# A change to a kernel

A Trainium2 kernel in Tile. Each change is traced through the code before it is run; then its result is given, and at the end why.

## The inputs

From the reference program:

~~~python
D_MODEL = 1024
BATCH = 1
SEQ = 1024
DEPTH = 1
DILATED_PATTERNS = ((128, 1), (512, 4), (2048, 16))
N_GROUPS = len(DILATED_PATTERNS)
HEADS_PER_GROUP = 4
N_HEADS_A = N_GROUPS * HEADS_PER_GROUP
HEAD_DIM = 128
QKV_WIDTH = N_HEADS_A * HEAD_DIM
ATTN_OUT = HEADS_PER_GROUP * HEAD_DIM
CONV_DIM = D_MODEL
CONV_WIDTH = 31
D_FF = 2816
FFN_CONV_WIDTH = 3
N_BUCKETS = 32
MAX_DISTANCE = 2048
IN_WIDTH = 3 * QKV_WIDTH + 2 * CONV_DIM + 2 * D_MODEL
RMS_EPS = 1e-6
LN_EPS = 1e-5
NEG_INF = -1e30
kernel_name = "hybrid_dilated_attn_conformer_convffn"
_drawn_inputs = setup_inputs
def setup_inputs(seed: int = 0) -> dict:
    key = jax.random.key(seed)
    ks = jax.random.split(key, 24)
    f32 = jnp.float32
    nrm = lambda k, shape, scale: jax.random.normal(k, shape, f32) * scale
    gain = lambda k, shape: 1.0 + 0.05 * jax.random.normal(k, shape, f32)
    return {
        "x": jax.random.normal(ks[0], (BATCH, SEQ, D_MODEL), f32),
        "w_in": nrm(ks[1], (DEPTH, D_MODEL, IN_WIDTH), D_MODEL ** -0.5),
        "b_gate": nrm(ks[2], (DEPTH, 2 * D_MODEL), 0.02),
        "rel_bias": nrm(ks[3], (N_BUCKETS, N_HEADS_A), 0.5),
        "w_attn_out": nrm(ks[4], (DEPTH, ATTN_OUT, D_MODEL), ATTN_OUT ** -0.5),
        "conv_dw_w": nrm(ks[5], (DEPTH, CONV_WIDTH, CONV_DIM), CONV_WIDTH ** -0.5),
        "conv_dw_b": nrm(ks[6], (DEPTH, CONV_DIM), 0.02),
        "conv_ln_g": gain(ks[7], (DEPTH, CONV_DIM)),
        "conv_ln_b": nrm(ks[8], (DEPTH, CONV_DIM), 0.02),
        "conv_pw_w": nrm(ks[9], (DEPTH, CONV_DIM, D_MODEL), CONV_DIM ** -0.5),
        "w_out": nrm(ks[10], (DEPTH, D_MODEL, D_MODEL), D_MODEL ** -0.5),
        "norm_mix_pre": gain(ks[11], (DEPTH, D_MODEL)),
        "norm_mix_post": gain(ks[12], (DEPTH, D_MODEL)),
        "norm_ffn_pre": gain(ks[13], (DEPTH, D_MODEL)),
        "norm_ffn_post": gain(ks[14], (DEPTH, D_MODEL)),
        "w_up": nrm(ks[15], (DEPTH, D_MODEL, 2 * D_FF), D_MODEL ** -0.5),
        "ffn_conv_w": nrm(ks[16], (DEPTH, FFN_CONV_WIDTH, 2 * D_FF), FFN_CONV_WIDTH ** -0.5),
        "ffn_conv_b": nrm(ks[17], (DEPTH, 2 * D_FF), 0.02),
        "w_down": nrm(ks[18], (DEPTH, D_FF, D_MODEL), D_FF ** -0.5),
    }
def setup_inputs(seed=0):
    import zlib
    import numpy as np
    out = dict(_drawn_inputs(seed))
    spreads = {}
    factors = {'b_gate': 8.0, 'conv_ln_b': 3.492, 'ffn_conv_b': 3.476}
    for name, (base, spread) in spreads.items():
        noise = np.random.default_rng([zlib.crc32(name.encode()), seed]).standard_normal(out[name].shape)
        drawn = base * np.exp(spread * noise) if base else spread * noise
        out[name] = __import__('jax').numpy.asarray(drawn.astype(out[name].dtype))
    for name, factor in factors.items():
        out[name] = (out[name] * factor).astype(out[name].dtype)
    return out
~~~

## The kernel

This version passes the check below. Parts that the changes do not touch are left out, as marked.

~~~python
import math
from contextlib import ExitStack
import numpy as np
import concourse.bass as bass
import concourse.tile as tile
from concourse import mybir
from concourse.masks import make_identity
from concourse._compat import with_exitstack
F32 = mybir.dt.float32
F32R = mybir.dt.float32r
I32 = mybir.dt.int32
AF = mybir.ActivationFunctionType
ALU = mybir.AluOpType
AX = mybir.AxisListType
P = 128
S = 1024
D = 1024
KC = D // P
NT = S // P
NH = 4
HD = 128
DFF = 2816
NF = DFF // P
TAPS = 31
RMS_EPS = 1e-6
# ... lines 26 to 32 left out
BCOLS = 1024
# ... lines 34 to 39 left out
    sel = np.zeros((33, BCOLS), np.float32)
    sel[32] = MASK
# ... lines 42 to 57 left out
        first = n == 0 if g == 0 else n % 2 == 0 if g == 1 else True
# ... lines 59 to 64 left out
def trunk_kernel(ctx: ExitStack, tc: tile.TileContext, a, out):
    nc = tc.nc
    PSUM = bass.MemoryType.PSUM
    const = ctx.enter_context(tc.tile_pool(name="const", bufs=1))
    wpool = ctx.enter_context(tc.tile_pool(name="wpool", bufs=1))
    dpool = ctx.enter_context(tc.tile_pool(name="dpool", bufs=32))
    psum = ctx.enter_context(tc.tile_pool(name="psum", bufs=1, space=PSUM))
    dram = ctx.enter_context(tc.tile_pool(name="dram", bufs=1, space=bass.MemoryType.DRAM))
    def pp_tile():
        return psum.tile([P, S], F32, tag="pp", name="pp", bufs=2)
    banks = [0]
    def ps_tile(shape=(P, 512), tag=None):
        if tag is None:
            tag = ("ps", "pt", "ps", "po")[banks[0] % 4]
            banks[0] += 1
        return psum.tile(list(shape), F32, tag=tag, name=tag, bufs=2 if tag == "ps" else 1)
    n_tiles = [0]
    def dt(dtype=F32, shape=(P, S)):
        n_tiles[0] += 1
        return dpool.tile(list(shape), dtype, tag="d", name=f"d{n_tiles[0]}", uniquify=True)
    def f(ap):
        return ap.bitcast(F32)
    ident = const.tile([P, P], F32, name="ident")
    make_identity(nc, ident)
    mix_g = const.tile([P, KC], F32, name="mix_g")
    ffn_g = const.tile([P, KC], F32, name="ffn_g")
    conv_w = const.tile([P, KC, TAPS], F32, name="conv_w")
    conv_b = const.tile([P, KC], F32, name="conv_b")
    gate_b = const.tile([P, 2 * KC], F32, name="gate_b")
# ... lines 94 to 105 stand in the diff
        t = pool.tile([P, n], F32, tag=f"{tag}t", name=f"{tag}t", bufs=2)
        nc.vector.tensor_scalar(h, ss, scale, eps, op0=ALU.mult, op1=ALU.add)
        nc.vector.tensor_scalar(t.bitcast(I32), h.bitcast(I32), 1, None, op0=ALU.logical_shift_right)
        nc.vector.tensor_scalar(y.bitcast(I32), t.bitcast(I32), -1.0, float(0x5F3759DF - (1 << 31)),
                                op0=ALU.mult, op1=ALU.add)
        nc.vector.tensor_scalar(h, h, 0.5, None, op0=ALU.mult)
        for _ in range(3):
            if n == 1:
                nc.vector.scalar_tensor_tensor(t, y, h, y, op0=ALU.mult, op1=ALU.mult)
            else:
                nc.vector.tensor_mul(t, y, y)
                nc.vector.tensor_mul(t, t, h)
            nc.vector.scalar_tensor_tensor(y, t, 1.5, y, op0=ALU.subtract, op1=ALU.mult)
        return y
    def transposed(rows, parts, gain, tag=None):
        n = len(rows)
        for k in range(KC):
            pt = ps_tile((P, n, P), tag)
            for t in range(n):
                nc.tensor.transpose(pt[:, t, :], rows[t][:, k * P:(k + 1) * P], ident)
            pt = pt.rearrange("p a b -> p (a b)")
            hi, lo = parts(k)
            nc.scalar.activation(hi, pt, AF.Copy, scale=gain[:, k:k + 1])
            nc.vector.scalar_tensor_tensor(lo, pt, gain[:, k:k + 1], f(hi), op0=ALU.mult, op1=ALU.subtract)
    def split(raw, shape, pool, tag, bufs):
        hi = pool.tile(list(shape), F32R, tag=f"{tag}h", name=f"{tag}h", bufs=bufs)
        lo = pool.tile(list(shape), F32R, tag=f"{tag}l", name=f"{tag}l", bufs=bufs)
        nc.scalar.copy(hi, raw)
        nc.vector.tensor_sub(lo, raw, f(hi))
        return hi, lo
    def load_pair(src, groups):
        res = []
        for g in range(groups):
            raw = wpool.tile([P, 2, 256], F32, tag="wr", name="wr", bufs=3)
            nc.sync.dma_start(raw, src[g])
            res.append(split(raw, (P, 2, 256), wpool, "w", 7))
        return res
    def load_v(g, k):
        raw = wpool.tile([P, NH * HD], F32, tag="wr", name="wr", bufs=3)
        nc.sync.dma_start(raw, a["w_v"][g, k])
        return split(raw, (P, NH * HD), wpool, "w", 7)
    def mm3(ps, lh, ll, rh, rl, first, last):
        nc.tensor.matmul(ps, lh, rh, start=first, stop=False)
        nc.tensor.matmul(ps, lh, rl, start=False, stop=False)
        nc.tensor.matmul(ps, ll, rh, start=False, stop=last)
    def project(w, c, x, ps, halves=(0, 1)):
        nk = 2 * len(w)
        cs = slice(c * P, c * P + P)
        for h in halves:
            for k in range(nk):
# ... lines 156 to 243 stand in the diff
                r = 4 if g == 1 else 8
                return ap.rearrange("p (i r) -> p r i", r=r)
            def blocks(ap, g):
                if g == 0:
                    return ap
                r = 4 if g == 1 else 8
                return ap.rearrange("p (r i) -> p r i", r=r)
            def values_of(g):
                vt = [dt(F32R, (P, NH, 2, HD)) for _ in range(NT)]
                st = 1 if g == 0 else 4 if g == 1 else 8
# ... lines 254 to 260 stand in the diff
                            ps = pv[t4 // 2][:, (t4 % 2) * 512:(t4 % 2) * 512 + 512]
                            sl = slice(o, o + (P - 1) * st + 1, st)
                            nc.tensor.matmul(ps, hTh[k][:, sl], wh, start=k == 0, stop=False)
                            nc.tensor.matmul(ps, hTh[k][:, sl], wl, start=False, stop=False)
                            nc.tensor.matmul(ps, hTl[k][:, sl], wh, start=False, stop=k == KC - 1)
                    for t4 in range(4):
                        src = pv[t4 // 2][:, (t4 % 2) * 512:(t4 % 2) * 512 + 512].rearrange("p (j c) -> p j c", c=HD)
                        dst = vt[half * 4 + t4]
                        nc.scalar.copy(dst[:, :, 0, :], src)
                        nc.vector.tensor_sub(dst[:, :, 1, :], src, f(dst[:, :, 0, :]))
                return vt
            def head(g, j, vt, n_out):
                bt = att.tile([P, 256], F32, tag="bias", name="bias", bufs=2)
# ... lines 274 to 280 left out
                qh, ql, kh, kl = (dt(F32R) for _ in range(4))
# ... lines 282 to 291 left out
            def core(g, j, bt, qk, vt):
# ... lines 293 to 298 left out
                    ps = ps_tile((P, 2, 256), "ps")
# ... lines 300 to 319 left out
                    pt = ps_tile((P, 4, P), "pt")
# ... lines 321 to 326 left out
                    po = ps_tile((P, 2, 2 * HD), "po")
# ... lines 328 to 339 left out
                def spill():
                    for scr, src in ((oscr, ost), (mscr, ml)):
# ... lines 342 to 344 left out
                        elif g == 1:
                            dst = scr.rearrange("(n q r) g j e -> q r n g j e", n=2, r=4)
                            for r in range(4):
                                nc.gpsimd.dma_start(dst[:, r, :, g, j, :], src[:, 2 * r:2 * r + 2, :])
                        else:
                            dst = scr.rearrange("(q b) g j e -> q b g j e", b=8)[:, :, g, j, :]
                            nc.gpsimd.dma_start(dst, src)
                ps = [scores(st) for st in steps[:2]]
                pe = softmax(steps[0], ps[0])
                for i, st in enumerate(steps):
                    if i + 2 < len(steps):
                        ps.append(scores(steps[i + 2]))
# ... lines 357 to 382 stand in the diff
            nc.scalar.dma_start(ln_g, a["ln_g"])
            nc.scalar.dma_start(ln_b, a["ln_b"])
            def nat_tile():
                return mid.tile([P, S], F32, tag="nat", name="nat", bufs=5)
            mls = mid.tile([P, NT, 3, NH, 2], F32, name="mls")
            beta = mid.tile([P, NT, 3, NH], F32, name="beta")
            wsum = mid.tile([P, NT, NH], F32, name="wsum")
# ... lines 390 to 405 left out
            def merge(n):
                if not aTh:
                    aTh.extend(dt(F32R) for _ in range(NH))
                    aTl.extend(dt(F32R) for _ in range(NH))
                ld = mid.tile([P, 3, NH, HD], F32, tag="ld", name="ld", bufs=2)
                nc.sync.dma_start(ld, oscr[n * P:(n + 1) * P])
                for g in range(3):
                    nc.vector.tensor_mul(ld[:, g], ld[:, g], beta[:, n, g].unsqueeze(2).to_broadcast((P, NH, HD)))
                nc.vector.tensor_add(ld[:, 0], ld[:, 0], ld[:, 1])
                nc.vector.tensor_add(ld[:, 0], ld[:, 0], ld[:, 2])
                pt = ps_tile((P, 4, P))
                for j in range(NH):
                    nc.tensor.transpose(pt[:, j, :], ld[:, 0, j, :], ident)
                cs = slice(n * P, (n + 1) * P)
                for j in range(NH):
# ... lines 421 to 431 stand in the diff
                for t in range(4 * h, 4 * h + 4):
                    x = nat_tile()
                    nc.sync.dma_start(x, convn[t * P:(t + 1) * P, :])
                    st = mid.tile([P, 2, 6], F32, tag="st", name="st", bufs=2)
# ... lines 436 to 439 left out
                    r = rsqrt_of(mv[:, 1:2], 1.0, LN_EPS, mid, "ln")
                    nc.vector.tensor_scalar(x, x, mv[:, 0:1], r, op0=ALU.subtract, op1=ALU.mult)
                    nat.append(x)
                for k in range(KC):
                    pt = ps_tile((P, 4, P))
# ... lines 445 to 447 left out
                    nc.scalar.activation(s, pt.rearrange("p a b -> p (a b)"), AF.Silu,
                                         scale=ln_g[:, k:k + 1], bias=ln_b[:, k:k + 1])
# ... lines 450 to 481 left out
        h2T, X = {}, {}
        tok = ctx.enter_context(tc.tile_pool(name="tok", bufs=1))
        def u_tile():
            return tok.tile([P, S], F32, tag="u", name="u", bufs=6)
        with tc.tile_pool(name="res", bufs=1) as res:
# ... lines 487 to 491 left out
                    raw = wpool.tile([P, 512], F32, tag="wr", name="wr", bufs=3)
# ... lines 493 to 502 left out
            for h in range(2):
                h2 = []
                for t in range(4):
# ... lines 506 to 515 left out
                    ss = res.tile([P, 4], F32, tag="ss", name="ss", bufs=2)
                    cols = [slice(q * 512, q * 512 + 512) for q in range(2)]
                    if T < NT - 1:
# ... lines 519 to 521 left out
                        po = oc
# ... lines 523 to 526 left out
                    for q, cs in enumerate(cols):
                        nc.vector.scalar_tensor_tensor(y[:, cs], po[:, cs], r, post[:, cs], op0=ALU.mult, op1=ALU.mult)
                        nc.vector.tensor_add(xr[:, cs], y[:, cs], xr[:, cs])
                        nc.scalar.activation(y[:, cs], xr[:, cs], AF.Square, accum_out=ss[:, 2 + q:3 + q])
                    nc.gpsimd.dma_start(x2s[T * P:(T + 1) * P, :], xr)
                    nc.vector.tensor_add(ss[:, 2:3], ss[:, 2:3], ss[:, 3:4])
                    r2 = rsqrt_of(ss[:, 2:3], 1.0 / D, RMS_EPS, res, "rp")
                    nc.vector.tensor_scalar(y, xr, r2, None, op0=ALU.mult)
                    h2.append(y)
                if h == 0:
                    for k in range(KC):
                        h2T[k] = dt(F32R, (P, 2, 512))
                    transposed(h2, lambda k: (h2T[k][:, 0], h2T[k][:, 1]), ffn_g)
        def parts(x):
# ... lines 541 to 550 stand in the diff
                c = k + 4 * n
                for t in range(4):
                    nc.tensor.transpose(pt[:, t, :], h2[t][:, c * P:c * P + P], ident)
                x = wide[k][:, n * 512:(n + 1) * 512]
                nc.scalar.activation(x, pt.rearrange("p a b -> p (a b)"), AF.Copy, scale=ffn_g[:, c:c + 1])
                X[("B12", "B22")[n], k] = parts(x)
        b12 = [w[:, 0:512] for w in wide]
        b22 = [w[:, 512:1024] for w in wide]
        ts = [u_tile() for _ in range(2)]
        ts = [ts[k // 2][:, (k % 2) * 512:(k % 2) * 512 + 512] for k in range(4)]
        for k in range(4):
            nc.vector.tensor_sub(ts[k], b12[k], f(h2T[k][:, 0]))
# ... lines 563 to 574 left out
    with tc.tile_pool(name="ffn", bufs=1) as ffn:
        fscr = dram.tile([NF, P, S], F32, name="fscr")
        uscr = dram.tile([2, 2, P, S], F32, name="uscr")
        def scaled(src, c):
            o = u_tile()
            nc.scalar.activation(o, src, AF.Identity, scale=ffn_w[:, c, 2:3], bias=ffn_b[:, c:c + 1])
            return o
        def taps(o, src, c):
            for k in (1, 0):
                d = 2 - k
                nc.vector.scalar_tensor_tensor(o[:, d:], src[:, :S - d], ffn_w[:, c, k:k + 1], o[:, d:],
                                               op0=ALU.mult, op1=ALU.add)
        def raw_tile(early=False):
            if early:
# ... lines 589 to 606 stand in the diff
            for h in range(2):
                for n, j in enumerate(js):
                    if n == 0:
                        both = pp_tile()
                        pss = [both[:, 0:512], both[:, 512:1024]]
                    else:
                        pss = [ps_tile(tag=tag) for tag in (("ps", "ps"), ("pt", "po"))[h]]
                    for c, ps in enumerate(pss):
                        for kh in range(2):
                            key = j, 2 * c + kh
                            if h == 0 or key not in kept:
                                w = wsplit(quadrant(*key))
                                if len(kept) < 7:
# ... lines 620 to 626 stand in the diff
                for c in range(2):
                    nc.gpsimd.dma_start(uscr[j, c], us[j, c])
        def plain_out(j):
            o = []
            for c in range(2):
                u = u_tile()
                nc.gpsimd.dma_start(u, uscr[j, c])
                o.append(scaled(u, c * NF + j))
                taps(o[c], u, c * NF + j)
# ... lines 636 to 678 stand in the diff
                self.ov = scaled(self.val, NF + self.j)
            def taps_gate(self):
                taps(self.og, self.gate, self.j)
            def gelu(self):
                nc.scalar.activation(self.og, self.og, AF.Gelu_apprx_tanh)
            def taps_val(self):
                taps(self.ov, self.val, NF + self.j)
            def join(self):
# ... lines 687 to 709 stand in the diff
        def finish(T, banks):
            xr = u_tile()
            nc.sync.dma_start(xr, x2s[T * P:(T + 1) * P, :])
            o = u_tile()
            nc.scalar.copy(o[:, cols[0]], banks[0])
            nc.vector.tensor_copy(o[:, cols[1]], banks[1])
            ss = ffn.tile([P, 2], F32, tag="ss", name="ss", bufs=2)
            for q, cs in enumerate(cols):
                sq = ffn.tile([P, 512], F32, tag="ws", name="sq", bufs=4)
                nc.scalar.activation(sq, o[:, cs], AF.Square, accum_out=ss[:, q:q + 1])
                nc.vector.tensor_mul(o[:, cs], o[:, cs], post[:, cs])
# ... lines 721 to 725 left out
        def down(h, late=3):
            wide = [pp_tile() for _ in range(2)]
            banks = [[w[:, cs] for cs in cols] for w in wide]
            banks += [[ps_tile(tag="ps") for _ in range(2)], [ps_tile(tag=tag) for tag in ("pt", "po")]]
            def load(k):
                ft = dt(F32R, (P, 2, 512))
                nc.gpsimd.dma_start(f(ft[:, 1]), fscr[k][:, h * 512:(h + 1) * 512])
                nc.scalar.copy(ft[:, 0], f(ft[:, 1]))
                nc.vector.tensor_sub(ft[:, 1], f(ft[:, 1]), f(ft[:, 0]))
                w = []
                for cs in cols:
                    raw = raw_tile()
                    nc.sync.dma_start(raw, a["w_down"][k * P:(k + 1) * P, cs])
                    w.append(wsplit(raw))
                return ft, w
# ... lines 741 to 758 left out
def _pairs(w, cols):
    K, N = w.shape
    blk = w.reshape(K // 256, 2, P, N // P, P)
    out = []
    for c0, c1 in cols:
        out.append(np.stack([blk[:, :, :, c0], blk[:, :, :, c1]], axis=3).transpose(0, 2, 1, 3, 4))
    return np.ascontiguousarray(np.stack(out).reshape(len(cols), K // 256, P, 2, 256))
def _quads(w, cols):
    blk = w.reshape(2, 4, P, w.shape[1] // P, P)
    out = [blk[:, :, :, c].transpose(0, 2, 1, 3).reshape(2, P, 512) for pair in cols for c in pair]
    return np.ascontiguousarray(np.stack(out).reshape(len(cols), 4, P, 512))
_OUT = ((1, S, D), "float32")
def _layout(i):
    w_in = i["w_in"][0]
    b = {"v": 24, "c_val": 36, "c_gate": 44, "g_a": 52, "g_c": 60}
    def vec(v):
        return np.ascontiguousarray(v.reshape(-1, P).T)
    two = [(2 * m, 2 * m + 1) for m in range(4)]
    return {
        "x": i["x"][0],
# ... lines 779 to 788 stand in the diff
        "w_up": _quads(i["w_up"][0], [(j, NF + j) for j in range(NF)]),
        "w_down": i["w_down"][0],
        "gate_b": vec(i["b_gate"][0]),
        "conv_w": np.ascontiguousarray(i["conv_dw_w"][0].reshape(TAPS, KC, P).transpose(2, 1, 0)),
        "conv_b": vec(i["conv_dw_b"][0]), "ln_g": vec(i["conv_ln_g"][0]), "ln_b": vec(i["conv_ln_b"][0]),
        "ffn_w": np.ascontiguousarray(i["ffn_conv_w"][0].reshape(3, 2 * NF, P).transpose(2, 1, 0)),
        "ffn_b": vec(i["ffn_conv_b"][0]),
    }
def kernel(**inputs):
    import concourse.bacc as bacc
    from concourse.bass_utils import run_bass_kernel_spmd
# ... lines 800 to 810 left out
~~~

## The check

Each version is built for the chip and then run in the instruction-level simulator with its race detector on. The run must end, and the outputs must be finite and agree with the reference within bounds. A version can fail by a data race, a semaphore race, a deadlock, NaN or inf, wrong values, a read of memory that it has not written, or a refusal by the build. The simulator fills memory that was never written with NaN and refuses most reads of bytes that still belong to an earlier tile. Tile gives a tile its slot at its first write; tiles of one tag take their slots in the order in which the code first writes them, while other ready work may be reordered; a deadlock over slots is found when the kernel is built. The race detector takes semaphore waits and drains, with what follows from them, as order. Queue order serves between TensorE's matmuls and transposes, except in the row-tile case below; on another engine it does not order a compute instruction's write after an earlier compute instruction's read, whatever the distance. It also counts as data races, when nothing orders them, two engines on one PSUM bank and 32-partition quadrant, reads included; two matmuls from different row tiles of one tiling mode into one bank and quadrant; and two Pool instructions in which different Q7 cores both read or both write the same 16 partitions, the cores being counted from each operand's start partition. A wait on an engine's compute instruction covers its earlier compute instructions. Most reads of SBUF or PSUM bytes last written under another tensor's name are refused, padding included.

## Change 1, to the kernel above

~~~diff
--- before.py
+++ after.py
@@ -94,12 +94,12 @@
     ffn_w = const.tile([P, 2 * NF, 3], F32, name="ffn_w")
     ffn_b = const.tile([P, 2 * NF], F32, name="ffn_b")
     def small_loads():
-        nc.scalar.dma_start(ffn_g, a["ffn_g"])
-        nc.scalar.dma_start(conv_w, a["conv_w"])
-        nc.scalar.dma_start(conv_b, a["conv_b"])
-        nc.scalar.dma_start(gate_b, a["gate_b"])
-        nc.scalar.dma_start(ffn_w, a["ffn_w"])
-        nc.scalar.dma_start(ffn_b, a["ffn_b"])
+        nc.gpsimd.dma_start(ffn_g, a["ffn_g"])
+        nc.gpsimd.dma_start(conv_w, a["conv_w"])
+        nc.gpsimd.dma_start(conv_b, a["conv_b"])
+        nc.gpsimd.dma_start(gate_b, a["gate_b"])
+        nc.gpsimd.dma_start(ffn_w, a["ffn_w"])
+        nc.gpsimd.dma_start(ffn_b, a["ffn_b"])
     def rsqrt_of(ss, scale, eps, pool, tag, n=1):
         h = pool.tile([P, n], F32, tag=f"{tag}h", name=f"{tag}h", bufs=2)
         y = pool.tile([P, n], F32, tag=f"{tag}y", name=f"{tag}y", bufs=2)
@@ -156,88 +156,266 @@
                 wh, wl = w[k // 2]
                 xh, xl = x(k, h)
                 mm3(ps[:, h * 512:h * 512 + 512], wh[:, k % 2, cs], wl[:, k % 2, cs], xh, xl, k == 0, k == nk - 1)
+    def wsplit(raw):
+        return split(raw, (P, 512), wpool, "w", 7)
+    WEIGHT = {"P1": "a11", "P2": "a12", "P3": "s4", "P4": "a22", "P5": "s1", "P6": "s2", "P7": "s3"}
+    OPERAND = {"P1": "B11", "P2": "B21", "P3": "B22", "P4": "T4", "P5": "T1", "P6": "T2", "P7": "T3"}
+    AT = {"P1": 2, "P5": 4, "P2": 7, "P6": 8, "P7": 10, "P3": 12, "P4": 13}
+    RAWS = ("a11", "a12", "a21", "a22")
+    AHEAD = 5
+    LO, HI = slice(0, 512), slice(512, 1024)
+    def product(ps, w, X, x, first, last, open_=False):
+        for k in range(4):
+            cs = slice(k * P, k * P + P)
+            xh, xl = X[x, k]
+            for n, (wp, xp) in enumerate(((w[0], xh), (w[0], xl), (w[1], xh))):
+                nc.tensor.matmul(ps, wp[:, cs], xp, start=first and k == 0 and n == 0,
+                                 stop=last and k == 3 and n == 2, skip_group_check=open_)
+    class Seven:
+        raws = {}
+        def __init__(self, src, X, j):
+            self.src, self.X, self.j = src, X, j
+            self.t = {}
+        def load(self, name, q):
+            self.t[name] = self.raws[name]()
+            nc.sync.dma_start(self.t[name], self.src[q])
+        def sum_(self, name, op, a, b):
+            self.t[name] = self.sum_tile()
+            getattr(nc.gpsimd, op)(self.t[name], self.t[a], self.t[b])
+        def split(self, p):
+            self.t[p] = wsplit(self.t[WEIGHT[p]])
+        def multiply(self, p):
+            if p == "P1":
+                self.b1, self.b2 = [ps_tile(tag=tag) for tag in (("ps", "ps"), ("pt", "po"))[self.n % 2]]
+            b = self.b1 if p in ("P1", "P2", "P3") else self.b2
+            product(b, self.t[p], self.X, OPERAND[p], p in ("P1", "P5"), False, True)
+        def take(self, p):
+            if p == "P5":
+                self.gate = self.out_tile()
+                nc.scalar.copy(self.gate[:, HI], self.b2)
+                nc.scalar.copy(self.b2, self.b1)
+            elif p == "P2":
+                nc.scalar.copy(self.gate[:, LO], self.b1)
+            elif p == "P6":
+                nc.scalar.copy(self.b1, self.b2)
+            elif p == "P7":
+                self.val = self.out_tile()
+                nc.vector.tensor_add(self.val[:, HI], self.b2, self.gate[:, HI])
+            elif p == "P3":
+                nc.vector.tensor_add(self.gate[:, HI], self.b1, self.gate[:, HI])
+            elif p == "P4":
+                nc.scalar.copy(self.val[:, LO], self.b2)
+        def steps(self):
+            yield from ((AT[p], 0, lambda p=p: self.multiply(p)) for p in AT)
+            yield from ((AT[p] - AHEAD, 2, lambda p=p: self.split(p)) for p in AT)
+            yield from ((AT[p], 5, lambda p=p: self.take(p)) for p in AT)
+            for at, name, q in ((-5, "a21", 2), (-5, "a22", 3), (-5, "a11", 0), (0, "a12", 1), (5, "a22", 3)):
+                yield at, 1, lambda name=name, q=q: self.load(name, q)
+            for at, *args in ((-3, "s1", "tensor_add", "a21", "a22"), (-2, "s3", "tensor_sub", "a11", "a21"),
+                              (-1, "s2", "tensor_sub", "s1", "a11"), (3, "s4", "tensor_sub", "a12", "s2")):
+                yield at, 3, lambda args=args: self.sum_(*args)
+            for at, what in self.after():
+                yield at, 4, what
+    def weave(pairs, sum_tile, extra=()):
+        todo = list((at, rank, -1, what) for at, rank, what in extra)
+        for n, pair in enumerate(pairs):
+            pair.n, pair.sum_tile = n, sum_tile
+            todo += [(7 * n + at, rank, n, what) for at, rank, what in pair.steps()]
+        with tc.manual_schedule():
+            for *_, what in sorted(todo, key=lambda x: x[:3]):
+                what()
     with ExitStack() as mix:
         hTh, hTl = [], []
         def full(xh, xl):
             return lambda k, h: (xh[k][:, h * 512:h * 512 + 512], xl[k][:, h * 512:h * 512 + 512])
         h_in = full(hTh, hTl)
-        with tc.tile_pool(name="xs", bufs=1) as xs:
-            xt = [dt() for _ in range(NT)]
-            for i in range(NT):
-                nc.sync.dma_start(xt[i], a["x"][i * P:(i + 1) * P, :])
-            nc.scalar.dma_start(mix_g, a["mix_g"])
-            hTh += [dt(F32R) for _ in range(KC)]
-            hTl += [dt(F32R) for _ in range(KC)]
-            first_w = None
-            for T0, n in ((0, 1), (1, 3), (4, 4)):
-                rows = xt[T0:T0 + n]
-                ss = xs.tile([P, 4], F32, tag="ss", name="ss", bufs=2)
-                for t in range(n):
-                    sq = xs.tile([P, D], F32, tag="sq", name="sq", bufs=2)
-                    nc.scalar.activation(sq, rows[t], AF.Square, accum_out=ss[:, t:t + 1])
-                r = rsqrt_of(ss[:, :n], 1.0 / D, RMS_EPS, xs, f"rx{n}", n)
-                for t in range(n):
-                    if n == 4 and t == 3:
-                        nc.scalar.mul(rows[t], rows[t], r[:, t:t + 1])
-                    else:
-                        nc.vector.tensor_scalar(rows[t], rows[t], r[:, t:t + 1], None, op0=ALU.mult)
-                ts = slice(T0 * P, (T0 + n) * P)
-                transposed(rows, lambda k: (hTh[k][:, ts], hTl[k][:, ts]), mix_g)
-                if not first_w:
-                    first_w = [load_v(0, k) for k in range(4)]
-            small_loads()
         convn = dram.tile([S, D], F32, name="convn")
         oscr = dram.tile([S, 3, NH, HD], F32, name="oscr")
         mscr = dram.tile([S, 3, NH, 2], F32, name="mscr")
         sigc = dram.tile([KC, P, S], F32, name="sigc")
         vscr = dram.tile([12, BCOLS], F32, name="vscr")
         bscr = dram.tile([12, P, BW[0]], F32, name="bscr")
+        cinscr = dram.tile([KC, P, S], F32, name="cinscr")
+        def conv_taps(m, cin, acc):
+            yield lambda: nc.vector.tensor_scalar(acc, cin[:, 0:S], conv_w[:, m, 0:1], conv_b[:, m:m + 1],
+                                                  op0=ALU.mult, op1=ALU.add)
+            for k in range(1, TAPS):
+                yield lambda k=k: nc.vector.scalar_tensor_tensor(acc, cin[:, k:k + S], conv_w[:, m, k:k + 1], acc,
+                                                                 op0=ALU.mult, op1=ALU.add)
+        def conv_half(nat, acc, q, tag=None):
+            pt = ps_tile((P, 4, P), "pt") if tag is None else pp_tile()[:, 0:512].rearrange("p (a b) -> p a b", b=P)
+            for k in range(4):
+                nc.tensor.transpose(pt[:, k, :], acc[:, (4 * q + k) * P:(4 * q + k + 1) * P], ident)
+            nc.scalar.copy(nat[:, q * 512:(q + 1) * 512], pt.rearrange("p a b -> p (a b)"))
+        def conv_store(m, nat):
+            nc.gpsimd.dma_start(
+                convn.rearrange("(n p) (m c) -> p n m c", p=P, c=P)[:, :, m, :],
+                nat[:, 0:S].rearrange("p (n c) -> p n c", c=P))
+        with tc.tile_pool(name="pre", bufs=1) as pre:
+            def raw_tile():
+                return pre.tile([P, 512], F32, tag="wq", name="wq", bufs=2)
+            def early_tile():
+                return wpool.tile([P, 512], F32, tag="wr", name="wr", bufs=3)
+            def u_tile():
+                return pre.tile([P, S], F32, tag="u", name="u", bufs=4)
+            def cin_tile():
+                return pre.tile([P, TAPS - 1 + S], F32, tag="cin", name="cin", bufs=2)
+            xt = [dt() for _ in range(NT)]
+            for i in range(4):
+                nc.sync.dma_start(xt[i], a["x"][i * P:(i + 1) * P, :])
+            nc.scalar.dma_start(mix_g, a["mix_g"])
+            small_loads()
+            hTh += [dt(F32R) for _ in range(KC)]
+            hTl += [dt(F32R) for _ in range(KC)]
+            def norm_rows(T0, n):
+                rows = xt[T0:T0 + n]
+                ss = pre.tile([P, 4], F32, tag="ss", name="ss", bufs=2)
+                for t in range(n):
+                    sq = dt()
+                    nc.scalar.activation(sq, rows[t], AF.Square, accum_out=ss[:, t:t + 1])
+                r = rsqrt_of(ss[:, :n], 1.0 / D, RMS_EPS, pre, f"rx{n}", n)
+                for t in range(n):
+                    if n == 4 and t >= 2:
+                        nc.scalar.mul(rows[t], rows[t], r[:, t:t + 1])
+                    else:
+                        nc.vector.tensor_scalar(rows[t], rows[t], r[:, t:t + 1], None, op0=ALU.mult)
+                return rows
+            for T0, n in ((0, 1), (1, 3)):
+                ts = slice(T0 * P, (T0 + n) * P)
+                transposed(norm_rows(T0, n), lambda k: (hTh[k][:, ts], hTl[k][:, ts]), mix_g)
+            X = {}
+            for k in range(KC):
+                for b, h in (("B11", LO), ("B12", HI)) if k < 4 else (("B21", LO), ("B22", HI)):
+                    X[b, k % 4] = (hTh[k][:, h], hTl[k][:, h])
+            cins = [cin_tile() for _ in range(2)]
+            kept = {}
+            def glu_plain(h):
+                for j in range(2):
+                    if j == 0:
+                        both = pp_tile()
+                        pss = [both[:, LO], both[:, HI]]
+                    else:
+                        pss = [ps_tile(tag=tag) for tag in (("ps", "ps"), ("pt", "po"))[h]]
+                    for c, ps in enumerate(pss):
+                        for kh in range(2):
+                            key = j, 2 * c + kh
+                            if h == 0 or key not in kept:
+                                raw = early_tile()
+                                nc.sync.dma_start(raw, a["w_glu"][key])
+                                w = wsplit(raw)
+                                if len(kept) < 6:
+                                    kept[key] = w
+                            else:
+                                w = kept[key]
+                            product(ps, w, X, ("B11", "B21", "B12", "B22")[2 * h + kh], kh == 0, kh == 1)
+                    cs = slice(TAPS - 1 + h * 512, TAPS - 1 + (h + 1) * 512)
+                    nc.scalar.activation(cins[j][:, cs], pss[0], AF.Sigmoid)
+                    nc.vector.tensor_mul(cins[j][:, cs], pss[1], cins[j][:, cs])
+            for cin in cins:
+                nc.gpsimd.memset(cin[:, 0:TAPS - 1], 0.0)
+            glu_plain(0)
+            for i in range(4, 8):
+                nc.sync.dma_start(xt[i], a["x"][i * P:(i + 1) * P, :])
+            rows = norm_rows(4, 4)
+            def parts(x, hi, lo):
+                nc.scalar.copy(hi, x)
+                nc.vector.tensor_sub(lo, x, f(hi))
+            wide = [u_tile() for _ in range(4)]
+            for k in range(4):
+                for n, tag in enumerate(("pt", "po")):
+                    pt = ps_tile((P, 4, P), tag)
+                    c = k + 4 * n
+                    for t in range(4):
+                        nc.tensor.transpose(pt[:, t, :], rows[t][:, c * P:c * P + P], ident)
+                    x = wide[k][:, n * 512:(n + 1) * 512]
+                    nc.scalar.activation(x, pt.rearrange("p a b -> p (a b)"), AF.Copy, scale=mix_g[:, c:c + 1])
+                    parts(x, hTh[c][:, HI], hTl[c][:, HI])
+            def operand(name, k, x):
+                t = dt(F32R, (P, 2, 512))
+                parts(x, t[:, 0], t[:, 1])
+                X[name, k] = (t[:, 0], t[:, 1])
+            b12 = [w[:, LO] for w in wide]
+            b22 = [w[:, HI] for w in wide]
+            sums = [dt() for _ in range(2)]
+            sums = [sums[k // 2][:, (LO, HI)[k % 2]] for k in range(4)]
+            for k in range(4):
+                nc.vector.tensor_sub(sums[k], b12[k], f(X["B11", k][0]))
+                nc.vector.tensor_sub(sums[k], sums[k], f(X["B11", k][1]))
+                operand("T1", k, sums[k])
+            for k in range(4):
+                nc.vector.tensor_sub(sums[k], b22[k], sums[k])
+                operand("T2", k, sums[k])
+            for k in range(4):
+                nc.gpsimd.tensor_sub(b12[k], b22[k], b12[k])
+                operand("T3", k, b12[k])
+            for k in range(4):
+                nc.vector.tensor_sub(b22[k], f(X["B21", k][0]), sums[k])
+                nc.vector.tensor_add(b22[k], b22[k], f(X["B21", k][1]))
+                operand("T4", k, b22[k])
+            glu_plain(1)
+            class Mix(Seven):
+                raws = {"a11": raw_tile, "a12": raw_tile, "a21": early_tile, "a22": early_tile}
+                out_tile = staticmethod(u_tile)
+            class Glu(Mix):
+                def after(self):
+                    g = lambda: self.gate
+                    return ((13, lambda: nc.scalar.activation(g(), g(), AF.Sigmoid)),
+                            (14, lambda: nc.vector.tensor_mul(g(), g(), self.val)),
+                            (15, lambda: nc.gpsimd.dma_start(cinscr[self.j], g())))
+            class Gates(Mix):
+                def open_(self, x, m):
+                    nc.scalar.activation(x, x, AF.Sigmoid, bias=gate_b[:, KC + m:KC + m + 1])
+                def after(self):
+                    m = 2 * self.j
+                    return ((13, lambda: self.open_(self.gate, m)),
+                            (14, lambda: nc.gpsimd.dma_start(sigc[m], self.gate)),
+                            (14, lambda: self.open_(self.val, m + 1)),
+                            (15, lambda: nc.gpsimd.dma_start(sigc[m + 1], self.val)))
+            extra = []
+            acc = [None]
+            def conv_start():
+                acc[0] = pre.tile([P, S], F32, tag="acc", name="acc", bufs=1)
+            for m, at in ((0, 3), (1, 40)):
+                cin = cins[m]
+                extra.append((at, 0, conv_start))
+                for i in range(TAPS):
+                    extra.append((at + i, 4.5, lambda m=m, cin=cin, i=i: list(conv_taps(m, cin, acc[0]))[i]()))
+                for q in range(2):
+                    extra.append((at + TAPS + 1 + q, -1, lambda cin=cin, q=q: conv_half(cin, acc[0], q, "pp")))
+                extra.append((at + TAPS + 4, 4.5, lambda m=m, cin=cin: conv_store(m, cin)))
+            weave([Glu(a["w_glu"][m], X, m) for m in range(2, KC)] + [Gates(a["w_gc"][m], X, m) for m in range(4)],
+                  lambda: pre.tile([P, 512], F32, tag="ws", name="ws", bufs=4), extra)
         with tc.tile_pool(name="att", bufs=1) as att:
             relb = att.tile([33, 12], F32, name="relb")
             sel = att.tile([33, BCOLS], F32, tag="cin", name="sel", bufs=2)
             vrow = att.tile([12, BCOLS], F32, tag="cin", name="vrow", bufs=2)
             nc.vector.memset(relb[32:33, :], 1.0)
-            nc.scalar.dma_start(relb[0:32, :], a["rel_bias"])
-            nc.scalar.dma_start(sel, a["sel"])
+            nc.gpsimd.dma_start(relb[0:32, :], a["rel_bias"])
+            nc.gpsimd.dma_start(sel, a["sel"])
             for h in range(2):
                 pv = ps_tile()
                 nc.tensor.matmul(pv[:12, :], relb, sel[:, h * 512:(h + 1) * 512], start=True, stop=True)
                 nc.vector.tensor_copy(vrow[:, h * 512:(h + 1) * 512], pv[:12, :])
-            nc.scalar.dma_start(vscr, vrow)
+            nc.gpsimd.dma_start(vscr, vrow)
             for g in range(3):
-                nc.scalar.dma_start(
+                nc.gpsimd.dma_start(
                     bscr[4 * g:4 * g + 4, :, :BW[g]],
                     vscr[4 * g:4 * g + 4, BOFF[g]:BOFF[g] + BW[g]].unsqueeze(1).to_broadcast((4, P, BW[g])))
             ready = []
-            def conv(m, cin):
+            def conv(m):
+                cin = att.tile([P, TAPS - 1 + S], F32, tag="cin", name="cin", bufs=2)
                 acc = att.tile([P, S], F32, tag="acc", name="acc", bufs=2)
+                nc.gpsimd.memset(cin[:, 0:TAPS - 1], 0.0)
+                nc.gpsimd.dma_start(cin[:, TAPS - 1:], cinscr[m])
                 with tc.high_priority(offset=-LAG):
-                    nc.vector.tensor_scalar(acc, cin[:, 0:S], conv_w[:, m, 0:1], conv_b[:, m:m + 1],
-                                            op0=ALU.mult, op1=ALU.add)
-                    for k in range(1, TAPS):
-                        nc.vector.scalar_tensor_tensor(acc, cin[:, k:k + S], conv_w[:, m, k:k + 1], acc,
-                                                       op0=ALU.mult, op1=ALU.add)
+                    for tap in conv_taps(m, cin, acc):
+                        tap()
                 ready.append((m, cin, acc))
             def conv_out():
                 m, nat, acc = ready.pop(0)
                 for q in range(2):
-                    pt = ps_tile((P, 4, P), "pt")
-                    for k in range(4):
-                        nc.tensor.transpose(pt[:, k, :], acc[:, (4 * q + k) * P:(4 * q + k + 1) * P], ident)
-                    nc.scalar.copy(nat[:, q * 512:(q + 1) * 512], pt.rearrange("p a b -> p (a b)"))
-                nc.gpsimd.dma_start(
-                    convn.rearrange("(n p) (m c) -> p n m c", p=P, c=P)[:, :, m, :],
-                    nat[:, 0:S].rearrange("p (n c) -> p n c", c=P))
-            def glu(m):
-                w = load_pair(a["w_glu"][m], 4)
-                pv, pg = pp_tile(), pp_tile()
-                cin = att.tile([P, TAPS - 1 + S], F32, tag="cin", name="cin", bufs=2)
-                project(w, 1, h_in, pg)
-                nc.scalar.activation(cin[:, TAPS - 1:], pg, AF.Sigmoid)
-                project(w, 0, h_in, pv)
-                nc.vector.memset(cin[:, 0:TAPS - 1], 0.0)
-                nc.vector.tensor_mul(cin[:, TAPS - 1:], pv, cin[:, TAPS - 1:])
-                conv(m, cin)
+                    conv_half(nat, acc, q)
+                conv_store(m, nat)
             def perm(ap, g):
                 if g == 0:
                     return ap
@@ -254,7 +432,7 @@
                 for half in range(2):
                     pv = [pp_tile() for _ in range(2)]
                     for k in range(KC):
-                        wh, wl = first_w[k] if (g, half) == (0, 0) and k < 4 else load_v(g, k)
+                        wh, wl = load_v(g, k)
                         for t4 in range(4):
                             T = half * 4 + t4
                             o = T * P if g == 0 else (T % 2) * 512 + T // 2 if g == 1 else T
@@ -357,26 +535,26 @@
                     nxt = softmax(steps[i + 1], ps[i + 1]) if i + 1 < len(steps) else None
                     values(st, pe)
                     pe = nxt
-            glus = {(0, 0): [0], (0, 1): [1], (0, 3): [2], (1, 1): [3], (1, 3): [4], (2, 1): [5], (2, 3): [6, 7]}
+            convs = {(0, 0): [2], (0, 2): [3], (1, 0): [4], (1, 2): [5], (2, 0): [6], (2, 2): [7]}
             for g in range(3):
                 vt = values_of(g)
                 for j in range(NH):
-                    head(g, j, vt, 0 if j % 2 == 0 else len(ready) if (g, j) == (2, 3) else min(len(ready), 1))
-                    for m in glus.get((g, j), ()):
-                        glu(m)
-            def gates(mp, which, sink):
-                w = load_pair(a["w_gate"][which * 4 + mp], 4)
+                    head(g, j, vt, j % 2 if (g, j) != (2, 3) else 0)
+                    for m in convs.get((g, j), ()):
+                        conv(m)
+            ga = {}
+            def gates(mp):
+                w = load_pair(a["w_gate"][mp], 4)
                 for c in range(2):
                     m = 2 * mp + c
                     pg = pp_tile()
                     project(w, c, h_in, pg)
-                    sg = dt()
-                    nc.scalar.activation(sg, pg, AF.Sigmoid, bias=gate_b[:, which * KC + m:which * KC + m + 1])
-                    sink(m, sg)
-            for mp in range(4):
-                gates(mp, 1, lambda m, sg: nc.sync.dma_start(sigc[m], sg))
-                if mp % 2:
-                    conv_out()
+                    ga[m] = dt()
+                    nc.scalar.activation(ga[m], pg, AF.Sigmoid, bias=gate_b[:, m:m + 1])
+            for mp in range(2):
+                gates(mp)
+            while ready:
+                conv_out()
         with tc.tile_pool(name="mid", bufs=1) as mid:
             ln_g = mid.tile([P, KC], F32, name="ln_g")
             ln_b = mid.tile([P, KC], F32, name="ln_b")
@@ -421,11 +599,10 @@
                     nc.scalar.copy(aTh[j][:, cs], pt[:, j, :])
                     nc.vector.tensor_sub(aTl[j][:, cs], pt[:, j, :], f(aTh[j][:, cs]))
             weights()
-            ga = {}
-            for mp in range(4):
-                gates(mp, 0, ga.__setitem__)
-                merge(2 * mp)
-                merge(2 * mp + 1)
+            for n in range(NT):
+                if n % 4 == 0:
+                    gates(2 + n // 4)
+                merge(n)
             cT = {}
             def norm_half(h):
                 nat = []
@@ -541,10 +718,11 @@
             t = dt(F32R, (P, 2, 512))
             nc.scalar.copy(t[:, 0], x)
             nc.vector.tensor_sub(t[:, 1], x, f(t[:, 0]))
-            return t
+            return t[:, 0], t[:, 1]
         wide = []
         for k in range(4):
-            X["B11", k], X["B21", k] = h2T[k], h2T[k + 4]
+            for n, b in enumerate(("B11", "B21")):
+                X[b, k] = (h2T[k + 4 * n][:, 0], h2T[k + 4 * n][:, 1])
             wide.append(dt())
             for n, tag in enumerate(("pt", "po")):
                 pt = ps_tile((P, 4, P), tag)
@@ -589,18 +767,9 @@
                 return wpool.tile([P, 512], F32, tag="wr", name="wr", bufs=3)
             return ffn.tile([P, 512], F32, tag="wq", name="wq", bufs=5)
         def quadrant(j, q):
-            raw = raw_tile(j < 2)
+            raw = raw_tile(True)
             nc.sync.dma_start(raw, a["w_up"][j, q])
             return raw
-        def wsplit(raw):
-            return split(raw, (P, 512), wpool, "w", 7)
-        def product(ps, w, x, first, last, open_=False):
-            for k in range(4):
-                cs = slice(k * P, k * P + P)
-                xh, xl = X[x, k][:, 0], X[x, k][:, 1]
-                for n, (wp, xp) in enumerate(((w[0], xh), (w[0], xl), (w[1], xh))):
-                    nc.tensor.matmul(ps, wp[:, cs], xp, start=first and k == 0 and n == 0,
-                                     stop=last and k == 3 and n == 2, skip_group_check=open_)
         def up_plain(js):
             us = {(j, c): u_tile() for j in js for c in range(2)}
             kept = {}
@@ -620,7 +789,7 @@
                                     kept[key] = w
                             else:
                                 w = kept[key]
-                            product(ps, w, ("B11", "B21", "B12", "B22")[2 * h + kh], kh == 0, kh == 1)
+                            product(ps, w, X, ("B11", "B21", "B12", "B22")[2 * h + kh], kh == 0, kh == 1)
                     for c, ps in enumerate(pss):
                         nc.scalar.copy(us[j, c][:, h * 512:(h + 1) * 512], ps)
             for j in js:
@@ -636,43 +805,11 @@
             nc.scalar.activation(o[0], o[0], AF.Gelu_apprx_tanh)
             nc.vector.tensor_mul(o[0], o[0], o[1])
             nc.gpsimd.dma_start(fscr[j], o[0])
-        WEIGHT = {"P1": "a11", "P2": "a12", "P3": "s4", "P4": "a22", "P5": "s1", "P6": "s2", "P7": "s3"}
-        OPERAND = {"P1": "B11", "P2": "B21", "P3": "B22", "P4": "T4", "P5": "T1", "P6": "T2", "P7": "T3"}
-        AT = {"P1": 2, "P5": 4, "P2": 7, "P6": 8, "P7": 10, "P3": 12, "P4": 13}
-        AHEAD = 5
-        class Seven:
+        class Up(Seven):
+            raws = {name: (lambda: ffn.tile([P, 512], F32, tag="wq", name="wq", bufs=5)) for name in RAWS}
+            out_tile = staticmethod(u_tile)
             def __init__(self, j):
-                self.j = j
-                self.t = {}
-            def load(self, name, q):
-                self.t[name] = quadrant(self.j, q)
-            def sum_(self, name, op, a, b):
-                self.t[name] = ffn.tile([P, 512], F32, tag="ws", name="ws", bufs=4)
-                getattr(nc.gpsimd, op)(self.t[name], self.t[a], self.t[b])
-            def split(self, p):
-                self.t[p] = wsplit(self.t[WEIGHT[p]])
-            def multiply(self, p):
-                if p == "P1":
-                    self.b1, self.b2 = [ps_tile(tag=tag) for tag in (("ps", "ps"), ("pt", "po"))[self.j % 2]]
-                b = self.b1 if p in ("P1", "P2", "P3") else self.b2
-                product(b, self.t[p], OPERAND[p], p in ("P1", "P5"), False, True)
-            def take(self, p):
-                lo, hi = slice(0, 512), slice(512, 1024)
-                if p == "P5":
-                    self.gate = u_tile()
-                    nc.scalar.copy(self.gate[:, hi], self.b2)
-                    nc.scalar.copy(self.b2, self.b1)
-                elif p == "P2":
-                    nc.scalar.copy(self.gate[:, lo], self.b1)
-                elif p == "P6":
-                    nc.scalar.copy(self.b1, self.b2)
-                elif p == "P7":
-                    self.val = u_tile()
-                    nc.vector.tensor_add(self.val[:, hi], self.b2, self.gate[:, hi])
-                elif p == "P3":
-                    nc.vector.tensor_add(self.gate[:, hi], self.b1, self.gate[:, hi])
-                elif p == "P4":
-                    nc.scalar.copy(self.val[:, lo], self.b2)
+                super().__init__(a["w_up"][j], X, j)
             def scale_gate(self):
                 self.og = scaled(self.gate, self.j)
             def scale_val(self):
@@ -687,23 +824,11 @@
                 nc.vector.tensor_mul(self.og, self.og, self.ov)
             def store(self):
                 nc.gpsimd.dma_start(fscr[self.j], self.og)
-            def steps(self):
-                yield from ((AT[p], 0, lambda p=p: self.multiply(p)) for p in AT)
-                yield from ((AT[p] - AHEAD, 2, lambda p=p: self.split(p)) for p in AT)
-                yield from ((AT[p], 5, lambda p=p: self.take(p)) for p in AT)
-                for at, name, q in ((-5, "a21", 2), (-5, "a22", 3), (-5, "a11", 0), (0, "a12", 1), (5, "a22", 3)):
-                    yield at, 1, lambda name=name, q=q: self.load(name, q)
-                for at, *args in ((-3, "s1", "tensor_add", "a21", "a22"), (-2, "s3", "tensor_sub", "a11", "a21"),
-                                  (-1, "s2", "tensor_sub", "s1", "a11"), (3, "s4", "tensor_sub", "a12", "s2")):
-                    yield at, 3, lambda args=args: self.sum_(*args)
-                for at, what in ((13, self.scale_gate), (14, self.taps_gate), (14, self.scale_val), (15, self.gelu),
-                                 (15, self.taps_val), (16, self.join), (17, self.store)):
-                    yield at, 4, what
+            def after(self):
+                return ((13, self.scale_gate), (14, self.taps_gate), (14, self.scale_val), (15, self.gelu),
+                        (15, self.taps_val), (16, self.join), (17, self.store))
         up_plain((0, 1))
-        todo = [(7 * n + at, rank, n, what) for n in range(NF - 2) for at, rank, what in Seven(n + 2).steps()]
-        with tc.manual_schedule():
-            for *_, what in sorted(todo, key=lambda x: x[:3]):
-                what()
+        weave([Up(n + 2) for n in range(NF - 2)], lambda: ffn.tile([P, 512], F32, tag="ws", name="ws", bufs=4))
         post = dt()
         nc.scalar.dma_start(post, a["norm_ffn_post"].to_broadcast((P, D)))
         cols = [slice(q * 512, q * 512 + 512) for q in range(2)]
@@ -779,10 +904,11 @@
         "mix_g": vec(i["norm_mix_pre"][0]), "norm_mix_post": i["norm_mix_post"],
         "ffn_g": vec(i["norm_ffn_pre"][0]), "norm_ffn_post": i["norm_ffn_post"],
         "rel_bias": i["rel_bias"], "sel": bias_selector(),
-        "w_glu": _pairs(w_in, [(b["c_val"] + m, b["c_gate"] + m) for m in range(KC)]),
+        "w_glu": _quads(w_in, [(b["c_gate"] + m, b["c_val"] + m) for m in range(KC)]),
+        "w_gc": _quads(w_in, [(b["g_c"] + m, b["g_c"] + m + 1) for m in range(0, KC, 2)]),
         "w_qk": _pairs(w_in, [(h, 12 + h) for h in range(12)]),
         "w_v": np.ascontiguousarray(w_in[:, b["v"] * P:(b["v"] + 12) * P].reshape(KC, P, 3, 512).transpose(2, 0, 1, 3)),
-        "w_gate": _pairs(w_in, [(b["g_a"] + m, b["g_a"] + m + 1) for m in range(0, 16, 2)]),
+        "w_gate": _pairs(w_in, [(b["g_a"] + m, b["g_a"] + m + 1) for m in range(0, KC, 2)]),
         "w_attn_out": _pairs(i["w_attn_out"][0], two),
         "conv_pw": _pairs(i["conv_pw_w"][0], two),
         "w_out": i["w_out"][0],
~~~

### Trace

1. Diff, in order.
   - `small_loads` moves six const loads to `nc.gpsimd`.
   - `Seven`, `product`, `wsplit` and `weave` move to trunk level.
   - Pool `xs` becomes `pre` (tags wq 2, u 4, cin 2, acc 1, ws 4, ss, rx1/rx3/rx4).
   - GLU blocks 0 and 1 run plainly; GLU 2 to 7 and the conv gates run as seven products, stored to `cinscr` and `sigc`.
   - Convs 0 and 1 run inside the weave on `pp` banks; convs 2 to 7 reload `cinscr` in `att`.
   - `first_w` goes; `gates` splits two in `att`, two in `mid`.
   - `X` values become tuples; `Up` subclasses `Seven`; `w_glu`, `w_gc`, `w_gate` are relaid.

2. Names. `raw_tile`, `u_tile`, `parts` and `X` are all bound again later in one function. `Mix.raws` stores function objects when the class is made, `out_tile = staticmethod(u_tile)` does too, and `X` is passed into each instance. `operand` calls the three-argument `parts` only before the rebinding. Inside the class the method `split` calls `wsplit`, which resolves the outer `split`. In `Up`, the comprehension's iterable `RAWS` and the lambda's `ffn` are function-level names. Names resolve.

3. Weight layout. `_quads` yields, per pair, column 0 K-half 0, K-half 1, then column 1: q = 2c+kh. `key = j, 2 * c + kh` matches, and loads q=0,1,2,3 are a11, a12, a21, a22. Column 0 is now `c_gate`: `Sigmoid` on `pss[0]` times `pss[1]`, and in `Glu.after` on `gate` times `val`. `w_gc` has four pairs from block 60 with bias `KC + m`. `w_gate` keeps g_a's four.

4. Algebra. T1 = `b12` - B11h - B11l; T2 = `b22` - T1 in place; T3 into `b12` after T1 has used it; T4 = B21h - T2 + B21l into `b22` after T3 has read it. P1+P2 gives C11. b2 becomes P1, then +P6 = U2, is copied to b1, then +P7 = U3. C22 = U3+P5, C12 = U2+P3+P5, C21 = U3+P4. `take("P5")` at 4 precedes P2 at 7, so b1 holds only P1 when copied. The Trainium skill's PSUM page says ScalarE writes leave has_written alone, so the bits P5 set still make P6 add. Correct.

5. Do 32 `d` slots suffice? hTh and hTl take 16. Before the second half: 4 x tiles, 1 sq, 16, 3 sq = 24; x tiles 4 to 7 and their sq reach at most 32. Then T1, T2, T3 (12) and two sums: 16+12+2 = 30 once the x tiles are dead. T4 k=0 gives 31, k=1 gives 32. k=2 would be the 33rd, but `sums[0]` and `sums[1]` share a tile whose last read is the subtraction at k=1, so it is free. At k=3 the second tile's last read precedes `operand`. All 16 operands plus 16 fit exactly, and the weave calls no `dt`. Closed by the order subtract, add, operand.

6. Weave slots for pair n at 7n.
   - wr (3): a21_0, a22_0 at -5; a21_1, a22_1 at 2; a22 again at 5; a21_2, a22_2 at 9. a21_0 ends at -2, a22_0 at -3, a21_1 at 5, a22_1 at 4, the reload at 8. At most three live.
   - wq (2): a11_0 at -5, ends -1; a12_0 at 0, ends 3; a11_1 at 2; a12_1 at 7. Two live.
   - ws (4): s3 of pair 0 ends at 5 rank 2; the next s3 comes at 5 rank 3.
   - u (4): gate 4 to 15, val 10 to 15; gate_2 at 18 follows the store of gate_0. The wide tiles ended before.
   - w (7): each split lives five ticks, multiply rank 0 before split rank 2, so five live. The last pair (n=9) ends at 78 in the same pattern.
   No allocation depends on a later line.

7. `glu_plain` slots. Eight keys at h=0: six are kept, the seventh takes the last slot, the eighth waits for the seventh's product. At h=1, (1,2) and (1,3) reload into slots whose products are earlier. No cycle.

8. PSUM. pp is four banks, ps two, pt and po one each: eight. Weave pair 2 takes `ps` at 16, after pair 0's last take at 13. `conv_half(..., "pp")` at 35, 36, 72 and 73 uses banks the weave otherwise leaves alone. Each accumulation group of the seven products has its own bank, so no `start` clears another's bits.

9. Conv 0 taps run at 3 to 33, transposes at 35 and 36; conv 1 allocates `acc` at 40, its first write following both transposes' reads of the single slot. `conv_half` overwrites `cin` only after the taps that read it; the tile dependencies order VectorE's reads before ScalarE's writes. Columns 0:30 come from the gpsimd memset, 30:542 and 542:1054 from the two `glu_plain` calls, all under that tile's name.

10. Convs in `att`: `cin` gets a memset on 0:30 and a DMA on 30:1054, waiting on the `cinscr` store by the DRAM tile's dependency. Queue: conv 2 after head (0,0), popped at (0,1); 3 at (0,3); on to 6 at (2,1); 7 queued after (2,2), `n_out` 0 at (2,3), drained by `while ready`. The pop inside `head` is not printed; the counts fit. All eight columns of `convn` are stored.

11. Is there room in `pre`? wq 4096, u 16384, cin 2×4224 = 8448, acc 4096, ws 8192, small 640: 41856 bytes. dpool 131072, wpool 34816, const about 2400: 210144. The SBUF page's limit, 224 KiB less 16, is about 208 KiB. The ffn phase's tok u 24576, wq 10240, ws 8192 already total 43008 beside the same pools, more than `pre`. Fits.

12. `ga`: four `d` tiles at `att`'s end with 16 hT; then gates 2 gives 22, merge adds 8 = 30, gates 3 gives 32. Still within 32.

13. Engines. `nc.gpsimd.tensor_sub` on `b12` and `b22` and the memsets touch only SBUF, all from partition 0, so Q7 cores keep their own partitions. VectorE multiplies read one PSUM input. Moved DMAs cast nothing. `parts` now returns two slices and `product` unpacks them; the FFN's `X["B11", k]` is a tuple as well. The unprinted T operands of the FFN come through the same helper as far as the lines show.

14. Weighing: no fault found. The riskiest new access is the T4 operand at k=2, the 33rd `d` tile, closed by the last read of `sums[1]` at k=1. Remaining doubt lies in unprinted lines and rounding of seven-product sums, whose form the FFN shares. The forecast is a pass.

Verdict before the run: it passes the check (chance of passing: 78 in 100).

### Result

The version passed the check. It also gave the right result on a Trainium2 chip.

## Why change 1 passed

A near version deadlocked:

~~~text
DeadlockException: Deadlock detected!
Tile d50_576 (needed by I-577, InstTensorCopy from kernel.py::321) is waiting for a slot of tag 'd' of pool 'dpool' (bufs=32); all of that tag's slots are held by d10_111, d11_112, d12_113, d13_114, d14_115, d15_116, d16_117, d17_118, d18_119, d19_120, d20_121, d21_122, d22_123, d23_124, d24_125, d34_506, d35_509, d36_514, d37_519, d38_524, d39_528, d40_532, d41_536, d42_540, d43_544, d44_548, d45_552, d46_556, d47_561, d48_566, d49_571, d9_110.
[cut]
~~~

From that version to this one:

~~~diff
--- before.py
+++ after.py
@@ -304,5 +304,5 @@
                                 nc.sync.dma_start(raw, a["w_glu"][key])
                                 w = wsplit(raw)
-                                if len(kept) < 7:
+                                if len(kept) < 6:
                                     kept[key] = w
                             else:
@@ -323,6 +323,6 @@
             wide = [u_tile() for _ in range(4)]
             for k in range(4):
-                for n in range(2):
-                    pt = ps_tile((P, 4, P))
+                for n, tag in enumerate(("pt", "po")):
+                    pt = ps_tile((P, 4, P), tag)
                     c = k + 4 * n
                     for t in range(4):
@@ -350,7 +350,7 @@
                 operand("T3", k, b12[k])
             for k in range(4):
-                nc.vector.tensor_sub(sums[k], f(X["B21", k][0]), sums[k])
-                nc.vector.tensor_add(sums[k], sums[k], f(X["B21", k][1]))
-                operand("T4", k, sums[k])
+                nc.vector.tensor_sub(b22[k], f(X["B21", k][0]), sums[k])
+                nc.vector.tensor_add(b22[k], b22[k], f(X["B21", k][1]))
+                operand("T4", k, b22[k])
             glu_plain(1)
             class Mix(Seven):
~~~

The tightest place is the T4 operand loop. When it starts, the tag `d` (`bufs=32`) holds 16 hT tiles, 12 operands T1 to T3 and two `sums` tiles, 30 in all. T4 for k=0 and 1 fills the pool. k=2 takes the slot of the first `sums` tile, whose last reader is the subtraction at k=1. k=3 takes the slot of the second.

That works because `nc.vector.tensor_sub(b22[k], f(X["B21", k][0]), sums[k])` writes into `b22`, a `u` tile, so the last read of `sums[3]` precedes the new tile's first write.

The near version wrote T4 into `sums[k]`, so `operand("T4", k, sums[k])` itself read the second `sums` tile. Its message lists d9 to d24 (16), d34 and d35 to d49 (15), which is 32. Counting creations (8 x tiles, 16 hT tiles, 8 `sq` tiles, then d33 and d34 for `sums`, then 12 operands T1 to T3 as d35 to d46) makes d34 the second `sums` tile and d50 T4 at k=3. The copy at I-577 then needs a slot that only its own source could free.

That a tile takes its slot at its first write is stated under "The check"; that it holds the slot until all its accessors, readers and writers, have run is Tile's release rule, and the message's list of holders fits it. The `len(kept)` and `("pt", "po")` edits are not tied to the printed part of this message, which is cut.

The trace in hindsight. The forecast was right. Step 5 decided it: 16+12+2 = 30, 32 after T4 k=1, then the two `sums` tiles freed in turn by "subtract, add, operand". The near version's 32 holders confirm that count. Recounted and agreeing: `pre` at 41856 bytes and 210144 in all, five live `w` splits, transposes at 35, 36, 72 and 73, and 22, 30, 32 in step 12. Step 14 names k=2 as the riskiest tile; the near version stuck at k=3, which step 5 also closes. Steps 10 and 13 rested on left-out lines (the pop in `head`, the FFN T operands), and step 12 on an unprinted `weights()`. The result settles these doubts, the space total and rounding included.

To carry over. When a full tile pool serves in-place intermediates and their derived operands, check for each new tile whether its first write reads the very tile whose slot it must inherit. Here the count of 32 is the same either way, and only which tile the result is written into decides it.
